# A change to a kernel

A Trainium2 kernel in raw Bass. Each change is traced through the code before it is run; then its result is given, and at the end why.

## The inputs

From the reference program:

~~~python
D_MODEL = 1024
BATCH = 1
SEQ = 1024
DEPTH = 1
PLE_DIM = 256
D_CONF = D_MODEL // 2
D_SC = D_MODEL // 2
N_GROUPS_CONF = 8
N_GROUPS_SC = 8
CONF_KERNEL = 31
SC_KERNEL = 3
FFN_KERNEL = 3
D_FF = 2816
EPS = 1e-6
W_IN_COLS = 2 * D_CONF + 3 * D_SC + 2 * D_MODEL
GRID_W = 64
CTX_LEN = 256
D_MIX = D_MODEL
D_ATTN = D_MIX // 2
D_POOL = D_MIX - D_ATTN
MLA_HEADS = 4
QK_NOPE_DIM = 128
QK_ROPE_DIM = 64
QK_HEAD_DIM = QK_NOPE_DIM + QK_ROPE_DIM
V_HEAD_DIM = D_ATTN // MLA_HEADS
Q_LORA_RANK = 256
KV_LORA_RANK = 128
ROPE_AXIS_DIM = QK_ROPE_DIM // 2
ROPE_BASE = 10000.0
POOL_WINDOWS = (2, 4, 8, 16)
POOL_GROUPS = len(POOL_WINDOWS)
POOL_GROUP_DIM = D_POOL // POOL_GROUPS
Q_BLOCK = 128
NORM_EPS = 1e-6
OFF_CQ = 0
OFF_CKV = OFF_CQ + Q_LORA_RANK
OFF_KR = OFF_CKV + KV_LORA_RANK
OFF_GA = OFF_KR + QK_ROPE_DIM
OFF_PIN = OFF_GA + D_ATTN
OFF_GP = OFF_PIN + D_POOL
D_IN_PROJ = OFF_GP + D_POOL
_drawn_inputs = setup_inputs
def setup_inputs(seed=0):
    out = dict(first_inputs(seed))
    for name, value in second_inputs(seed + 1).items():
        if name != "x":
            out[name + "_2"] = value
    return out
def setup_inputs(seed=0):
    import zlib
    import numpy as np
    out = dict(_drawn_inputs(seed))
    spreads = {}
    factors = {'b_gate': 8.0,
     'conv_a_b': 4.79,
     'ln_a_g': 3.21,
     'ln_a_b': 8.0,
     'conv_f_b': 6.214,
     'g_ple': 7.987,
     'ctx_2': 8.0,
     'c_ctx_2': 8.0,
     'b_mod_2': 5.488,
     'norm_g_2': 3.107,
     'q_lora_g_2': 8.0,
     'w_uq_2': 4.478,
     'kv_lora_g_2': 8.0,
     'q_norm_g_2': 8.0,
     'k_norm_g_2': 8.0,
     'pool_scale_2': 4.412}
    for name, (base, spread) in spreads.items():
        noise = np.random.default_rng([zlib.crc32(name.encode()), seed]).standard_normal(out[name].shape)
        drawn = base * np.exp(spread * noise) if base else spread * noise
        out[name] = __import__('jax').numpy.asarray(drawn.astype(out[name].dtype))
    for name, factor in factors.items():
        out[name] = (out[name] * factor).astype(out[name].dtype)
    return out
~~~

## The kernel

This version passes the check below. Parts that the changes do not touch are left out, as marked.

~~~python
import concourse.bass as bass
from concourse import mybir
from contextlib import ExitStack
F32 = mybir.dt.float32
F32R = mybir.dt.float32r
ALU = mybir.AluOpType
ACT = mybir.ActivationFunctionType
AX = mybir.AxisListType
P = 128
S = 1024
D = 1024
KD = D // P
H = 512
# ... lines 14 to 16 left out
DFF = 2816
NF = DFF // P
NDC = 6
PAIRS = NF - 2
# ... lines 21 to 23 left out
NKEY = S + CTX
KT = NKEY // P
HEADS, NOPE, ROPE, VD = 4, 128, 64, 128
QH = NOPE + ROPE
# ... lines 28 to 33 left out
ROWS = [
    [("conv_a_w", 124), ("conv_a_b", 4)],
    [("b_gate", 16), ("ln_a_g", 4), ("ln_a_b", 4), ("conv_b_w", 12), ("g_ffn", 8), ("conv_f_b", 22),
     ("g_ple", 8), ("g_final", 8), ("norm_g_2", 8), ("b_mod_2", 24), ("q_lora_g_2", 2),
# ... lines 38 to 40 left out
COL = {}
for _b, _bin in enumerate(ROWS):
    _at = _b * P
    for _name, _n in _bin:
        COL[_name] = _at
# ... lines 46 to 75 left out
def ds(i, n=1):
    return bass.ds(i, n)
def build_program(nc, A, out, ydram, fdram):
# ... lines 79 to 103 left out
    ones = at("ones", [P, P], F32, o_c + 512)
    tab = at("tab", [P, 3 * P], F32, o_c + 1024)
    small = at("small", [P, 128], F32, o_c + 2560)
    cs = at("silu_c", [P, KD, 2], F32, o_c + 3072)
    mod_sb = at("mod_sb", [P, 24, 2], F32, o_c + 3200)
    rotm = at("rotm", [ROPE, ROPE], F32, o_c + 3392)
# ... lines 110 to 144 left out
    cosb = at("cosb", [ROPE, S], F32, o_xah)
    sinb = at("sinb", [ROPE, S], F32, o_xah + KB4)
# ... lines 147 to 152 left out
    krot = at("k_rot", [ROPE, NKEY], F32, o_r + 27648)
    ckvT = at("ckv_t", [P, NKEY], F32, o_t)
    krT = at("kr_t", [ROPE, NKEY], F32, o_t + 5120)
    sqkr = at("sq_kr", [ROPE, NKEY], F32, o_t + 10240)
# ... lines 157 to 172 left out
    sqk = at("sq_head", [P, NKEY], F32, o_xbh + 53248)
    qwork = at("q_rope_work", [P, S], F32, o_xbh + 58368)
# ... lines 175 to 182 left out
    PS = nc.alloc_psum_tensor("ps", [P, 4096], F32)
    ST, SC, MODB = 2048, 3584, 3072
    sems = {}
    def sem(name):
        if name not in sems:
            sems[name] = nc.alloc_semaphore(name)
        return sems[name]
# ... lines 190 to 195 left out
    def col(name, k, p=P):
        return tab[0:p, COL[name] + k:COL[name] + k + 1]
    def dcol(name, k):
        return tab[:, ds(k + COL[name])]
    def tile(x, k, a=0, b=1024):
        if isinstance(k, int):
            return x[:, k, a:b]
        return x[:, ds(k), a:b].rearrange("p o n -> p (o n)")
# ... lines 204 to 214 left out
    def wsum_part(r):
        return wsum[:, r, H:S]
    def comb_source(u, n):
        return raw_part(u, {0: 0, 1: 1, 6: 3}[n]) if n in (0, 1, 6) else wsum_part({2: 1, 3: 2, 4: 0, 5: 3}[n])
    def comb_source_ready(engine, q, u, n):
        if n == 0:
            engine.wait_ge(sem(f"st_raw{u % 2}"), q * 128 + 64 * (u // 2 + 1))
        elif n in (2, 3, 5):
            engine.wait_ge(sem("st_sum"), q * 16 + (4 * u + {2: 2, 3: 3, 5: 4}[n]))
# ... lines 224 to 229 stand in the diff
        return slice(H * (n % 2), H * (n % 2 + 1)), n // 2
    def free(job):
        return pair_free[job.slot], job.half() + 1
    def settle(engine):
        engine.wait_ge(sem("consts_in"), 48)
    def sync_program(sp):
        def load(slab, dst_cols, src, first=False):
            if not first:
                sp.wait_ge(split_done, slab.val(-1))
            sp.dma_start(dst_cols, src).then_inc(raw_in[slab.slot], 16)
        def slab8(slab, w, c, first=False):
            load(slab, raw[:, slab.slot, :].rearrange("p (k n) -> p k n", n=P),
                 w[:, ds(c, P)].rearrange("(k p) n -> p k n", p=P), first)
        def slabk(slab, w, kts, c, n=P, r0=0):
            load(slab, raw[:, slab.slot, 0:kts * n].rearrange("p (k n) -> p k n", n=n),
                 w[ds(r0, kts * P), ds(c, n)].rearrange("(k p) n -> p k n", p=P))
        w_in, w_up, w_down = A["w_in"][0], A["w_up"][0], A["w_down"][0]
        L = Lin(SLABS["glu"])
        def x_rows(t, n, arrived):
            sp.dma_start(xn[:, t:t + n, :], A["x"][0, t * P:(t + n) * P, :].rearrange("(t p) f -> p t f", p=P)).then_inc(sem(arrived), 16)
        x_rows(0, 1, "load_in0")
        sp.dma_start(gbc[:, :], A["g_mix"][0:1, :].to_broadcast([P, D])).then_inc(sem("consts_in"), 16)
# ... lines 252 to 268 left out
        def x_columns(u, m):
            to = xcols[u][:, m, :] if isinstance(m, int) else xcols[u][:, ds(m), :].rearrange("p o n -> p (o n)")
            sp.dma_start(to.rearrange("p (t f) -> p t f", f=P),
                         A["x"][0, :, ds(m * P + u * 4 * P, P)].rearrange("(t p) f -> p t f", p=P)).then_inc(sem(f"load_in{u}"), 16)
        for name, c, w2, a, b, off in (("mix_b", 3584, A["w_b_out"][0], 0, 3, 5), ("mix_b", 3584, A["w_b_out"][0], 3, 8, -3),
                                       ("mix_a", 2560, A["w_a_out"][0], 0, 2, 0), ("mix_a", 2560, A["w_a_out"][0], 2, 6, 0),
                                       ("mix_a", 2560, A["w_a_out"][0], 6, 8, 0)):
# ... lines 276 to 284 left out
        with sp.Fori(0, KD // 2) as q:
            for u in range(2):
                slab8(Lin(SLABS["wo"] + u, 2, q), A["w_o"][0], q * (2 * P) + u * P)
# ... lines 288 to 290 left out
        def comb_raw(i, u, tile_col):
            for r in range(4):
                sp.dma_start(raw_part(u, r).rearrange("p (k n) -> p k n", n=P),
                             w_up[H * (r % 2):H * (r % 2 + 1), ds(tile_col + DFF * (r // 2), P)].rearrange("(k p) n -> p k n", p=P)
                             ).then_inc(sem(f"st_raw{u % 2}"), 16)
        def f_store(src, t):
            sp.wait_ge(sem("f_ready"), t + 1)
            to = fdram[t] if isinstance(t, int) else fdram[ds(t, 1)].rearrange("o p n -> (o p) n")
            sp.dma_start(to, src[:, 0:S]).then_inc(sem("f_out"), 16)
# ... lines 300 to 316 left out
        with sp.Fori(0, (PAIRS - 2) // 2) as q:
# ... lines 318 to 321 left out
        sp.wait_ge(sem("st_split"), 7 * (PAIRS - 1))
        down_slab(0, 0)
        down_slab(0, 1)
        f_store(T[1], NF - 2)
        sp.wait_ge(sem("f_out"), 16 * (NF - 1))
        sp.wait_ge(sem("st_done"), 4 + 7 * PAIRS - 3)
        f_load(0)
        sp.wait_ge(sem("st_done"), 4 + 7 * PAIRS)
        sp.dma_start(cstage[:, :, :], A["ctx_2"][0].rearrange("(t p) f -> p t f", p=P)).then_inc(sem("ctx_p_in"), 16)
        sp.dma_start(pstage[:, :, :], A["p"][0, 0].rearrange("(t p) f -> p t f", p=P)).then_inc(sem("ctx_p_in"), 16)
# ... lines 332 to 341 stand in the diff
                    sp.wait_ge(sem("f_out"), 16 * NF)
                f_load({7: 3, 11: 4, 19: 5}[n])
        for u in range(2):
            slabk(Lin(SLABS["w_ple"] + u), A["w_ple"][0], 2, u * H, H)
        with sp.Fori(0, KD // 2) as q:
            for u in range(2):
                slab8(Lin(SLABS["ple"] + u, 2, q), A["w_ple_gate"][0], q * (2 * P) + u * P)
        w2 = A["w_in_2"][0]
        L = Lin(SLABS["mla_in"])
# ... lines 351 to 353 left out
        sp.dma_start(cosb[:, :], A["rope_cos"]).then_inc(sem("rope_in"), 16)
        sp.dma_start(sinb[:, :], A["rope_sin"]).then_inc(sem("rope_in"), 16)
# ... lines 356 to 366 left out
        for u in range(2):
            slab = Lin(SLABS["w_pool"] + u)
            load(slab, raw[:, slab.slot, 0:2 * P].rearrange("p (g n) -> p g n", n=P),
                 A["w_pool_2"][0, 2 * u:2 * u + 2].rearrange("g p n -> p g n"))
        for n, gq in enumerate(GROUPS):
            slab8(Lin(SLABS["pool"] + n), w2, OFF_GP + gq * P)
        w_kv, w_q = A["w_ukv_2"][0], A["w_uq_2"][0]
# ... lines 374 to 392 left out
        sp.dma_start(csq[:, :], A["rope_q"]).then_inc(sem("rope_in"), 16)
# ... lines 394 to 396 left out
        slab8(L, A["w_out_2"][0], 0)
        slab8(L + 1, A["w_out_2"][0], P)
# ... lines 399 to 402 left out
        for m in range(2, 8):
            slab8(L + m, A["w_out_2"][0], m * P)
# ... lines 405 to 410 left out
    def pool_program(pool, n_slabs):
        def split(slab, first=False, lag=0, hi=None, lo=None, n=1024):
# ... lines 413 to 420 left out
            nc.gpsimd.tensor_tensor(small[:, 106 + slab.slot:107 + slab.slot], ones[:, 0:1], ones[:, 0:1], ALU.mult)
# ... lines 422 to 441 left out
        for begin, end, lag in ((2, SLABS["ffn"] + 4, 0), (SLABS["ple"], SLABS["w_pool"], 0),
                                (SLABS["pool"], SLABS["heads"], 0),
                                (SLABS["out"] + 2, n_slabs, 0)):
            if begin == SLABS["ple"]:
                comb_token_lo(0)
                comb_token_lo(1)
                with pool.Fori(0, PAIRS // 4) as q:
# ... lines 449 to 452 left out
                pool.wait_ge(sem("st_done"), 4 + 7 * PAIRS - 2)
                split(L)
                f_low(0)
                pool.wait_ge(sem("st_done"), 4 + 7 * PAIRS)
# ... lines 457 to 462 left out
                for u in range(2):
                    cols = slice(u * H, u * H + H)
# ... lines 465 to 469 left out
            if begin == SLABS["out"] + 2:
# ... lines 471 to 477 left out
                for h in range(HEADS):
                    for t in range(8):
                        pool.wait_ge(sem("rs"), 8 * h + t + 1)
# ... lines 481 to 489 left out
    def tensor_program(pe):
        mm = nc.tensor.matmul
        def split_products(dst, whk, wlk, rhk, rlk, first, last, begun=None):
            n = len(dst)
            done = None
            for w, r, f, l in ((whk, rhk, True, False), (whk, rlk, False, False), (wlk, rhk, False, True)):
                for j in range(n):
                    ins = mm(dst[j], w, r[j], start=first and f, stop=last and l)
# ... lines 498 to 502 left out
        def gemm(job, slab, rh, rl, kts, wcol, new_slab=True, n=1024, each_k=None, waited=KD, order=None,
# ... lines 504 to 510 left out
            for n_k, k in enumerate(order):
# ... lines 512 to 515 left out
                if weights is None:
                    w = slice(wcol(k), wcol(k) + P)
# ... lines 518 to 526 left out
        def warm(n, bank=6):
            for _ in range(n):
                mm(PS[:, H * bank:H * (bank + 1)].rearrange("p (t n) -> p t n", n=P), ones[:, :],
                   ident[:, :].unsqueeze(1).to_broadcast([P, 4, P]), start=True, stop=True)
# ... lines 531 to 538 left out
        def column_sums(src, n, at_col, ready, count):
            pe.wait_ge(ready, count)
            for t in range(n):
                last = mm(PS[:, SC + at_col + t:SC + at_col + t + 1], src[:, t * P:(t + 1) * P],
                          ones[:, 0:1], start=True, stop=True)
            last.then_inc(sem("cols_pe"), 1)
        def broadcast(dg, n, count):
            pe.wait_ge(sem("diag"), count)
            d = dg.rearrange("p t n -> p (t n)")
            for a in range(0, n * P, H):
                b = min(a + H, n * P)
                last = mm(PS[:, ST + a:ST + b], ones[:, :], d[:, a:b], start=True, stop=True)
# ... lines 551 to 558 left out
        def glu_half(u, c, ks):
            J, L = Lin(JOBS["glu"] + u), Lin(SLABS["glu"] + u)
            q = slice(H * c, H * (c + 1))
# ... lines 562 to 607 left out
        for a in (0, H):
            last = mm(PS[:, ST + a:ST + a + H], ones[:, :], T[1][:, a:a + H], start=True, stop=True)
# ... lines 610 to 635 left out
            per = 8 // kts
            for m in range(KD):
                if sums is not None and m >= 3:
                    sums(m - 3)
                if between is not None:
                    between(m)
                gemm(J + m, L + m // per, hi, lo, kts, lambda k: k * (P * per) + (m % per) * P, new_slab=m % per == 0,
                     begins=begins if m == 0 else 1, each_k=(sem("f_lo"), 4 * c - 2) if m == 0 else None)
        def mod_columns(g, macs):
# ... lines 645 to 651 stand in the diff
        J, L = Lin(JOBS["ffn"]), Lin(SLABS["ffn"])
        def up_sums(n):
            if n == 6:
                column_sums(rbc, 8, 0, sem("ss_done"), 9)
        def up_scale(n):
            if n == 4:
                broadcast(T[3][:, 0:1024].rearrange("p (t n) -> p t n", n=P), 8, 2)
        gemm(J, L, XBh, XBl, KD, w8, each_k=(sem("fx_lo"), 0), between=up_sums)
        gemm(J + 1, L + 1, XBh, XBl, KD, w8, between=up_scale)
        for k in range(2, 4):
            gemm(J + k, L + k, XBh, XBl, KD, w8)
        def combination(q, u, n):
# ... lines 664 to 673 left out
            else:
                pe.wait_ge(sem("st_read"), q * 40 + (10 * u + (1, 3, 4, 6, 7, 9)[n - 1]))
# ... lines 676 to 681 left out
            for k in range(4):
                w = slice(cols.start + k * P, cols.start + (k + 1) * P)
                for i, (wp, bp) in enumerate(((whi, bh), (whi, bl), (wlo, bh))):
                    last = mm(o, wp[:, s, w], bp[:, k, :], start=k == 0 and i == 0, stop=k == 3 and i == 2)
            last.then_inc(sem("st_done"), 1)
        pe.wait_ge(pair_free[0], (Lin(JOBS["ffn"]) + 4).half())
        with pe.Fori(0, PAIRS // 4) as q:
# ... lines 689 to 696 left out
        pe.wait_ge(sem("st_copied"), PAIRS + 1)
        pe.wait_ge(sem("st_read"), 10 * PAIRS + 4)
        for k in range(4):
# ... lines 700 to 703 left out
            for m in range(2):
                w = slice(k * 2 * P + m * P, k * 2 * P + m * P + P)
# ... lines 706 to 712 left out
        for t in range(2):
            pe.wait_ge(sem("cs_ready"), t + 1)
            transposes(Lin(JOBS["ctx"] + t), [cstage[:, t, k * P:(k + 1) * P] for k in range(KD)])
        for k in range(2):
            pe.wait_ge(sem("ctx_p_in"), 32)
            transposes(Lin(JOBS["p"] + k), [pstage[:, t, k * P:(k + 1) * P] for t in range(8)])
        def columns_due(c):
            def hook(m):
                of = 8 * c + m - 3
# ... lines 722 to 728 stand in the diff
        def square_sums(m):
            pe.wait_ge(sem("fx_sq"), 9 + m)
            for t in range(8):
                last = mm(PS[:, SC + 128 + 8 * m + t:SC + 129 + 8 * m + t], T[1 + 2 * (m % 2)][:, t * P:(t + 1) * P],
                          ones[:, 0:1], start=True, stop=True)
            last.then_inc(sem("cols_pe") if m == KD - 1 else sem("ss_done"), 1)
        def end_sums(n):
            if n in (2, 4):
                square_sums(n // 2 + 5)
        ffn_down(NDC - 1, 3, square_sums)
        def p_product(J, m):
            gemm(J, None, XAh[:, 4:6, :], XAl[:, 4:6, :], 2, lambda k: (k, slice(m * P, m * P + P)), new_slab=False,
# ... lines 741 to 749 left out
        def part_sums(src, at_col, final=False):
            for t in range(8):
                last = mm(PS[:, SC + at_col + t:SC + at_col + t + 1], src[:, t * P:(t + 1) * P], ones[:, 0:1], start=True, stop=True)
# ... lines 753 to 768 left out
        def key_tile(u, k):
            if u == 0:
                pe.wait_ge(sem("h_lo"), k + 2)
            j, w = J + 2 + u, slice(k * P, (k + 1) * P)
# ... lines 773 to 789 left out
        def key_sums(n):
            if n == 4:
                pe.wait_ge(sem("lora_sq"), 4)
                for t in range(KT):
                    mm(PS[:, SC + 32 + t:SC + 33 + t], sqkr[:, t * P:(t + 1) * P], ones[0:ROPE, 0:1], start=True, stop=True)
# ... lines 795 to 808 left out
        for a in (0, H):
            last = mm(PS[0:ROPE, ST + a:ST + a + H], rotm[:, :], krT[:, a:a + H], start=True, stop=True)
# ... lines 811 to 817 left out
        for n, gq in enumerate(GROUPS):
            gemm(J + 2 * n, L + n, XBh, XBl, KD, w8)
            pe.wait_ge(sem("branch2_lo"), n + 1)
            gemm(J + (2 * n + 1), None, XAh[:, 4 + gq:5 + gq, :], XAl[:, 4 + gq:5 + gq, :], 1,
                 lambda k: (gq, slice(0, P)), new_slab=False, weights=(wpoolh, wpooll))
        def three(out, wh, wl, rh, rl, first=True, final=True):
            f = mm(out, wh, rh, start=first, stop=False)
            mm(out, wh, rl, start=False, stop=False)
            return f, mm(out, wl, rh, start=False, stop=final)
        def key_product(h, c):
            w = slice(0, NOPE)
            slot = Lin(SLABS["heads"] + h).slot
            k = slice(H * c, min(H * (c + 1), NKEY))
            first, last = three(PS[:, k], whi[:, slot, w], wlo[:, slot, w], CKh[:, k], CKl[:, k])
            if c == 0:
                first.then_inc(slab_begun, 1)
            return last
# ... lines 835 to 843 stand in the diff
            k0, k1 = ((0, 4), (4, 8), (8, 10))[j]
            if j == 2:
                pe.wait_ge(sem("kbc_read"), 3 * h + 1)
            for k in range(k0, k1):
                o = H * (5 + j % 2) + (k - k0) * P
                last = mm(PS[:, o:o + P], rcp[:, k:k + 1].to_broadcast([P, P]), ident[:, :], start=True, stop=True)
            last.then_inc(sem("kbc"), 1)
        def query_product(h, c, col, at_bank, sums=None):
            slot = Lin(SLABS["heads"] + h).slot
            q = slice(H * c, H * (c + 1))
            for k in range(2):
                w = slice(NOPE + 2 * P * k + col, NOPE + 2 * P * k + col + P)
                o = PS[:, H * (at_bank + c):H * (at_bank + c + 1)]
                mm(o, whi[:, slot, w], CQh[:, k, q], start=k == 0, stop=False)
                if sums is not None:
                    key_sum(sums + 2 * k)
                mm(o, whi[:, slot, w], CQl[:, k, q], start=False, stop=False)
                if sums is not None:
                    key_sum(sums + 2 * k + 1)
                last = mm(o, wlo[:, slot, w], CQh[:, k, q], start=False, stop=k == 1)
# ... lines 864 to 877 left out
        def scores(g, a, k0, k1, sums=None):
            q = slice(P * (2 * (g % 4) + a), P * (2 * (g % 4) + a + 1))
            o = PS[:, NKEY * a + k0:NKEY * a + k1]
            k = slice(k0, k1)
            mm(o, QNh[:, q], KNh[:, k], start=True, stop=False)
            if sums is not None:
                query_sum(sums)
            mm(o, QNh[:, q], KNl[:, k], start=False, stop=False)
            if sums is not None:
                query_sum(sums + 1)
            mm(o, QNl[:, q], KNh[:, k], start=False, stop=False)
            if sums is not None:
                query_sum(sums + 2)
            mm(o, QRs[:, q], KRs[:, k], start=False, stop=False)
            if sums is not None:
                query_sum(sums + 3)
            return mm(o, QRs[:, q], KRl[:, k], start=False, stop=True)
        def pv(g):
# ... lines 896 to 899 left out
            o = PS[:, SC:SC + 2 * P]
            v = slice(VD * (h % 2), VD * (h % 2 + 1))
            for k in range(KT):
                if k % 4 == 0:
                    pe.wait_ge(sem("pt_lo"), 6 * g + 4 + k // 4)
                mm(o, Vh[:, k, v], PTh[:, k, :], start=k == 0, stop=False)
                mm(o, Vh[:, k, v], PTl[:, k, :], start=False, stop=False)
                last = mm(o, Vl[:, k, v], PTh[:, k, :], start=False, stop=k == KT - 1)
# ... lines 908 to 911 left out
        for h in range(HEADS):
# ... lines 913 to 945 left out
            if h % 2 == 0:
                pe.wait_ge(sem("kn_lo"), 3 * h + 3)
                pe.wait_ge(sem("qr_f"), h + 1)
                wv = slice(5 * P, 7 * P)
                for i in range(KT // 2):
                    for k in (2 * i, 2 * i + 1):
                        keys = slice(k * P, (k + 1) * P)
                        o = PS[:, H * (2 + i) + 2 * P * (k % 2):H * (2 + i) + 2 * P * (k % 2 + 1)]
                        mm(o, CKh[:, keys], whi[:, L.slot, wv], start=True, stop=False)
                        mm(o, CKh[:, keys], wlo[:, L.slot, wv], start=False, stop=False)
                        last = mm(o, CKl[:, keys], whi[:, L.slot, wv], start=False, stop=True)
# ... lines 957 to 963 left out
            if h % 2 == 0:
                pe.wait_ge(sem("v_lo"), 5 * (h // 2) + 3)
            scores(g, 0, 1024, 1280)
            scores(g, 1, 0, 256)
            pe.wait_ge(sem("k_rcp"), h + 1)
            if h % 2 == 0:
                pe.wait_ge(sem("v_lo"), 5 * (h // 2 + 1))
            if h:
# ... lines 972 to 981 stand in the diff
            for g in range(4 * h + 1, 4 * h + 4):
                pe.wait_ge(sem("s_read"), 2 * g - 1)
                scores(g, 0, 0, 512)
                if g > 4 * h + 1:
                    turn(g - 1, 0)
                scores(g, 0, 512, 1024)
                if g == 4 * h + 1:
                    turn(g - 1, 0)
                turn(g - 1, 1)
# ... lines 991 to 1025 left out
                last.then_inc(sem("yt_pe"), 1)
    def one(f):
        return f[0], 1
    cqs = at("sq_cq", [P, 2, S], F32, o_xah + 4 * KB4)
    var, sd, rcp = small[:, 0:16], small[:, 16:32], small[:, 32:48]
    ssq, c_ss = small[:, 48:56], small[:, 56:58]
    Gx, Gc, gfn = small[:, 64:72], small[:, 72:80], small[:, 80:88]
    rql, rqs = small[:, 88:96], small[:, 96:104]
    eps_col = small[:, 64:65]
# ... lines 1035 to 1041 stand in the diff
        def root(n, count):
            act.wait_ge(sem("var"), count)
            fn(sd[:, 0:n], var[:, 0:n], ACT.Sqrt).then_inc(sem("sd"), 1)
        act.dma_start(ident[:, :], A["ident"]).then_inc(sem("consts_in"), 16)
        act.dma_start(rotm[:, :], A["rotate"]).then_inc(sem("consts_in"), 16)
        act.wait_ge(sem("consts_set"), 2)
        fn(sd[:, 12:13], ones[:, 0:1], ACT.Sqrt)
        def x_square(t):
            act.wait_ge(*((sem("load_in0"), 16), (sem("load_in1"), 16), (sem("xn_in2"), 16), (sem("load_in0"), 32), (sem("load_in1"), 32))[t if t < 2 else t // 2 + 1])
# ... lines 1051 to 1066 left out
        for b, bin_ in enumerate(ROWS):
            r = 0
            for name, n in bin_:
                src = A[name]
                if name in ("q_norm_g_2", "k_norm_g_2"):
                    act.dma_start(rows[r:r + 1, b, :], src[0:1, 0:P]).then_inc(sem("rows_in"), 16)
                    act.dma_start(rows[r + 1:r + 2, b, 0:ROPE], src[0:1, P:QH]).then_inc(sem("rows_in"), 16)
                    if name == "q_norm_g_2":
                        for u in range(2):
                            act.dma_start(rows[r + 1:r + 2, b, ROPE:P].rearrange("r (a u j) -> r a u j", u=2, j=16)[:, :, u, :],
# ... lines 1077 to 1094 left out
        for k, name in enumerate(("c_2", "c_ctx_2")):
            fn(cs[:, :, k], tab[:, COL[name]:COL[name] + KD], ACT.Silu).then_inc(sem("cs"), 1)
# ... lines 1097 to 1107 left out
        def gate_sigmoid(name, a, b, c0):
            with act.Fori(a, b) as m:
# ... lines 1110 to 1112 left out
                fn(T[0][:, 0:S], pair(J), ACT.Sigmoid, bias=dcol("b_gate", m + c0)).then_inc(*one(free(J)))
# ... lines 1114 to 1125 left out
        for i in range(4):
            act.wait_ge(sem("ln_n"), i + 1)
            fn(conv[:, i, :], conv[:, i, :], ACT.Silu, scale=col("ln_a_g", i), bias=col("ln_a_b", i)).then_inc(sem("a_silu"), 1)
# ... lines 1129 to 1149 left out
        def token_combs(ks):
            act.wait_ge(job_done, JOBS["ffn"])
            for k in ks:
                for to, u in ((2, 0), (1, 1)) if k < 4 else ((3, 0), (0, 1)):
                    fn(tcf[:, to, k % 4, :], R[:, k, H * u:H * (u + 1)], ACT.Copy, scale=col("g_ffn", k)).then_inc(sem("tc_act"), 1)
# ... lines 1155 to 1188 left out
        def comb_out(q, u, final=False):
# ... lines 1190 to 1192 left out
            act.wait_ge(sem("st_read"), q * 40 + (10 * u + 9))
# ... lines 1194 to 1203 left out
            act.wait_ge(sem("st_read"), q * 40 + (10 + 10 * u + 8))
            act.wait_ge(sem("f_out"), t * 16)
            fn(T[1][:, 0:S], T[0][:, 0:S], ACT.Identity, scale=dcol("conv_f_w", t), bias=dcol("conv_f_b", t)).then_inc(sem("fc_tap"), 1)
            if not final:
                weight_hi(q, g + 10)
        with act.Fori(0, PAIRS // 4 - 1) as q:
            for u in range(4):
                comb_out(q, u)
        for u in range(4):
# ... lines 1213 to 1236 stand in the diff
                    act.wait_ge(sem("ctx_p_in"), 32)
                    if t == 0:
                        act.wait_ge(sem("st_read"), 10 * PAIRS + 10)
                    else:
                        act.wait_ge(sem("c_sq"), 1)
                    fn(rbc[:, :], cstage[:, t, :], ACT.Square, accum_out=c_ss[:, t:t + 1]).then_inc(sem("c_sq"), 1)
# ... lines 1243 to 1249 stand in the diff
                    fn(ctxT[:, :, t * P:(t + 1) * P], pair(J).rearrange("p (m n) -> p m n", n=P), ACT.Copy).then_inc(*one(free(J)))
                for k in range(2):
                    J = Lin(JOBS["p"] + k)
                    act.wait_ge(job_done, J.val(1))
                    fn(XAh[:, 4 + k, :], pair(J), ACT.Copy).then_inc(sem("pt_hi"), 1)
        for m in range(KD):
            act.wait_ge(*free(Lin(JOBS["ffn_end"] + m)))
            fn(XBh[:, m, :], R[:, m, :], ACT.Copy, scale=col("g_ple", m)).then_inc(sem("fx_hi"), 1)
            act.wait_ge(sem("mod_pe"), MODG)
# ... lines 1259 to 1265 left out
        for m in range(8):
            fn(ctxT[:, m, :], ctxT[:, m, :], ACT.Identity, scale=Gc[:, m:m + 1], bias=mod_sb[:, m, 1:2]).then_inc(sem("hc_f"), 1)
# ... lines 1268 to 1287 left out
        def rope_out(j, a, b):
            act.wait_ge(job_done, j.val(1))
            fn(sqkr[:, a:b], pair(j, 0, b - a, ROPE), ACT.Square).then_inc(sem("lora_sq"), 1)
            fn(krT[:, a:b], pair(j, 0, b - a, ROPE), ACT.Copy, scale=col("k_norm_g_2", 1, ROPE)).then_inc(*one(free(j)))
# ... lines 1292 to 1294 left out
        for m in range(8):
            act.wait_ge(sem("h_n"), m + 1)
            fn(XBh[:, m, :], hT[:, m, :], ACT.Identity, bias=mod_sb[:, m, 0:1]).then_inc(sem("h_hi"), 1)
# ... lines 1298 to 1326 left out
        for n, gq in enumerate(GROUPS):
# ... lines 1328 to 1333 left out
            act.dma_start(inv[:, :], A["inv_cnt"][gq:gq + 1, :].to_broadcast([P, S])).then_inc(sem("inv_in"), 16)
# ... lines 1335 to 1351 left out
        def exponentials(g, a):
            t = 2 * (g % 4) + a
            act.wait_ge(sem("nbias"), 2 * g + a + 1)
            fn(Pr[a][:, :], Pr[a][:, :], ACT.Exp, scale=rqs[:, t:t + 1], bias=nbias[:, a:a + 1],
               accum_out=rsum4[:, t % 4:t % 4 + 1]).then_inc(sem("p_exp"), 1)
        for h in range(HEADS):
            before = 4 * h - 1
            for c in range(3):
                if h:
                    turned_hi(before, c)
                k = slice(H * c, min(H * (c + 1), NKEY))
                act.wait_ge(sem("kn_pe"), 3 * h + c + 1)
                fn(KNh[:, k], PS[:, k], ACT.Copy, scale=col("k_norm_g_2", 0)).then_inc(sem("kn_hi"), 1)
            for c in range(3):
                k = slice(H * c, min(H * (c + 1), NKEY))
                act.wait_ge(sem("kn_lo"), 3 * h + c + 1)
                fn(sqk[:, k], PS[:, k], ACT.Square).then_inc(sem("kn_sq"), 1)
            if h:
                turned_hi(before, 3)
            else:
                for v in range(2):
                    fn(KRs[ROPE * v:ROPE * (v + 1), :], krot[:, :], ACT.Copy).then_inc(sem("kr_hi"), 1)
            act.wait_ge(sem("rope_pe"), h + 1)
            fn(qwork[ROPE:P, :], PS[0:ROPE, 3 * H:5 * H], ACT.Square).then_inc(sem("qr_sq"), 1)
# ... lines 1376 to 1382 left out
            fn(sqk[:, 0:H], PS[:, 0:H], ACT.Square).then_inc(sem("qn_sq"), 1)
            if h == 0:
                act.wait_ge(sem("kr_lo"), 1)
                fn(KRl[ROPE:P, :], f32(KRl[0:ROPE, :]), ACT.Copy).then_inc(sem("kr_lo"), 1)
# ... lines 1387 to 1389 left out
            fn(QRs[0:ROPE, :], qwork[0:ROPE, :], ACT.Copy).then_inc(sem("qr_hi"), 1)
            act.wait_ge(sem("k_var"), h + 1)
            fn(ksd, kvar, ACT.Sqrt, scale=1.0 / QH, bias=eps_col).then_inc(sem("k_sd"), 1)
            act.wait_ge(sem("qn_lo"), 2 * h + 2)
            fn(sqk[:, H:S], PS[:, H:S], ACT.Square).then_inc(sem("qn_sq"), 1)
# ... lines 1395 to 1426 left out
    def vector_program(dve):
        tt, ts, stt = nc.vector.tensor_tensor, nc.vector.tensor_scalar, nc.vector.scalar_tensor_tensor
        marks = [0]
        steps = [0]
        def link(ins):
            steps[0] += 1
            ins.then_inc(sem("chain"), 1)
            dve.wait_ge(sem("chain"), steps[0])
        def after_all(s, k):
            marks[0] += 1
            c = 58 + marks[0] % 6
            nc.vector.memset(small[:, c:c + 1], 0.0).then_inc(s, k)
        def rstd(n, width, cols, count, roots, dg=None, dcount=None, at_col=0, to=None, src=None):
            dve.wait_ge(sem("cols_pe"), cols)
            ts(var[:, 0:n], PS[:, SC + at_col:SC + at_col + n] if src is None else src, 1.0 / width, EPS, ALU.mult, ALU.add).then_inc(sem("var"), 1)
            dve.wait_ge(sem("sd"), count)
            to = rcp[:, 0:n] if to is None else to
            link(nc.vector.reciprocal(to, sd[:, 0:n]))
            if dg is not None:
                diagonals(dg, n, to)
        def diagonals(dg, n, src):
            tt(dg, ident[:, :].unsqueeze(1).to_broadcast([P, n, P]), src.unsqueeze(2).to_broadcast([P, n, P]),
               ALU.mult).then_inc(sem("diag"), 1)
        nc.vector.memset(rows[:, :, :], 0.0).then_inc(sem("consts_set"), 1)
        nc.vector.memset(ones[:, :], 1.0).then_inc(sem("consts_set"), 1)
# ... lines 1452 to 1454 left out
        def x_rcp(t):
            dve.wait_ge(sem("row_sd"), t + 1)
            nc.vector.reciprocal(rcp[:, t:t + 1], sd[:, t:t + 1]).then_inc(sem("chain"), 1)
            steps[0] += 1
# ... lines 1459 to 1461 left out
        for t in range(9):
            if t < 8:
                dve.wait_ge(sem("chain"), t + 1)
# ... lines 1465 to 1479 left out
        after_all(sem("mod_mac"), 1)
        after_all(sem("mod_read"), 1)
        def tap(i, k, count):
            if k == 0:
                ts(tile(conv, i), tile(gpad, i, 0, S), dcol("conv_a_w", i), dcol("conv_a_b", i),
                   ALU.mult, ALU.add).then_inc(sem("conv_tap"), 1)
            else:
                dve.wait_ge(sem("conv_tap"), count)
                stt(tile(conv, i), tile(gpad, i, k, k + S), dcol("conv_a_w", i + 4 * k), tile(conv, i),
# ... lines 1489 to 1506 stand in the diff
            J = Lin(JOBS["glu"], 2, i)
            dve.wait_ge(*free(J))
            dve.wait_ge(job_done, J.val(2))
            tt(tile(gpad, i, LPAD, LPAD + S), pair(J + 1), T[0][:, 0:S], ALU.mult).then_inc(*one(free(J + 1)))
            dve.wait_ge(*free(J + 1))
        glu_product(0)
        dve.wait_ge(sem("tab_pe"), 1)
        nc.vector.tensor_copy(tab[:, :], PS[:, ST:ST + 3 * P]).then_inc(sem("tab_ready"), 1)
# ... lines 1515 to 1630 left out
        def token_comb(n):
            to, a, b, ready = ((2, 1, 2, 8), (1, 0, 1, 16), (0, 0, 2, 16), (3, 3, 0, 16))[n]
# ... lines 1633 to 1635 left out
            tt(tcf[:, to, :, :], tcf[:, a, :, :], tcf[:, b, :, :], ALU.subtract).then_inc(sem("tc_dve"), 1)
# ... lines 1637 to 1643 left out
        def taps(t):
            for w in range(1, TAPS_F):
                dve.wait_ge(sem("fc_tap"), t * 3 + w)
                stt(T[1][:, 0:S], T[0][:, w:w + S], dcol("conv_f_w", t + NF * w), T[1][:, 0:S],
# ... lines 1648 to 1658 left out
        def first_product(t):
            dve.wait_ge(sem("gelu"), t + 1)
            tt(T[1][:, 0:S], T[1][:, 0:S], T[2][:, 0:S], ALU.mult).then_inc(sem("f_ready"), 1)
        def weight_sums(q, u):
# ... lines 1663 to 1666 left out
            if not isinstance(q, int) or q or u:
# ... lines 1668 to 1674 left out
        def comb_pair(q, u, following):
            t = q * 4 + (u + 2)
            first, second = slice(0, H), slice(H, S)
# ... lines 1678 to 1681 left out
            def step(ins):
                ins.then_inc(sem("st_read"), 1)
            def after(k):
                dve.wait_ge(sem("st_read"), q * 40 + (10 + 10 * u + k))
# ... lines 1686 to 1699 left out
            dve.wait_ge(sem("f_ready"), t)
# ... lines 1701 to 1713 left out
            tt(T[1][:, 0:S], T[1][:, 0:S], T[2][:, 0:S], ALU.mult).then_inc(sem("f_ready"), 1)
# ... lines 1715 to 1717 left out
        after_all(sem("st_read"), 10)
# ... lines 1719 to 1735 left out
        with dve.Fori(0, PAIRS // 4 - 1) as q:
            for u in range(4):
                comb_pair(q, u, (q, u + 1))
        q = PAIRS // 4 - 1
# ... lines 1740 to 1755 left out
        for c in range(NDC - 1):
# ... lines 1757 to 1759 left out
                    dve.wait_ge(sem("pt_hi"), k + 1)
                    tt(XAl[:, 4 + k, :], pair(J), f32(XAh[:, 4 + k, :]), ALU.subtract).then_inc(*one(free(J)))
            for m in range(8):
                down(c, m)
                if mod_rows_at(c, m):
                    for r in mod_rows_at(c, m):
                        g, k = r // 8, r % 8
                        if r == 0:
                            dve.wait_ge(sem("f_out"), 16 * NF)
# ... lines 1769 to 1776 stand in the diff
                dve.wait_ge(job_done, J.val(1))
                tt(R[:, m, :], pair(J), R[:, m, :], ALU.add).then_inc(*one(free(J)))
            if m >= 1:
                dve.wait_ge(sem("fx_hi"), 8 + m)
                stt(XBl[:, m - 1, :], R[:, m - 1, :], col("g_ple", m - 1), f32(XBh[:, m - 1, :]), ALU.mult, ALU.subtract).then_inc(sem("fx_lo"), 1)
        dve.wait_ge(sem("cols_pe"), 3)
        link(nc.vector.tensor_reduce(tmp8, PS[:, SC + 128:SC + 192].rearrange("p (m t) -> p t m", t=8), AX.X, ALU.add))
        rstd(8, D, 3, 3, 3, T[0][:, 0:1024].rearrange("p (t n) -> p t n", n=P), src=tmp8)
        read_mod(MODG - 1)
        dve.wait_ge(sem("mod_read"), 7)
        gfc = tab[:, COL["g_final"]:COL["g_final"] + 8]
        ngc = tab[:, COL["norm_g_2"]:COL["norm_g_2"] + 8]
        link(ts(tmp8b, mod_sb[:, 8:16, 1], 1.0, None, ALU.add))
        tt(Gc, tmp8b, ngc, ALU.mult).then_inc(sem("gx_ready"), 1)
        link(ts(tmp8, mod_sb[:, 8:16, 0], 1.0, None, ALU.add))
# ... lines 1792 to 1822 left out
        link(nc.vector.tensor_reduce(tot, PS[:, SC:SC + 32].rearrange("p (s u t) -> p s t u", s=2, u=2), AX.X, ALU.add))
        ts(var[:, 0:8], tot[:, 0, :], 1.0 / D, EPS, ALU.mult, ALU.add).then_inc(sem("chain"), 1)
        steps[0] += 1
# ... lines 1826 to 1831 left out
        for m in range(9):
            if m < 8:
                stt(hT[:, m, :], R[:, m, :], Gx[:, m:m + 1], PS[:, ST:ST + S], ALU.mult, ALU.mult).then_inc(sem("h_n"), 1)
            if m >= 1:
                dve.wait_ge(sem("h_hi"), m)
                dve.wait_ge(sem("h_n"), m)
                stt(XBl[:, m - 1, :], hT[:, m - 1, :], mod_sb[:, m - 1, 0:1], f32(XBh[:, m - 1, :]),
# ... lines 1839 to 1846 left out
        link(nc.vector.tensor_copy(krc, PS[:, SC + 32:SC + 32 + KT]))
# ... lines 1848 to 1856 left out
        tt(U3[0:ROPE, 0:S], PS[0:ROPE, ST:ST + S], sinb[:, :], ALU.mult).then_inc(sem("krot_mul"), 1)
# ... lines 1858 to 1861 left out
        tt(krot[:, 0:S], krot[:, 0:S], U3[0:ROPE, 0:S], ALU.add).then_inc(sem("krot_done"), 1)
# ... lines 1863 to 1870 left out
        for at_n, gq in enumerate(GROUPS):
# ... lines 1872 to 1874 left out
            for s in range(gq + 1):
# ... lines 1876 to 1880 left out
                if at_n == 0 and s == 1:
                    rstd(8, 256, 6, 6, 5, at_col=16, to=rql)
# ... lines 1883 to 1892 left out
            dve.wait_ge(sem("branch2_hi"), at_n + 1)
            tt(XAl[:, 4 + gq, :], pl[:, :], f32(XAh[:, 4 + gq, :]), ALU.subtract).then_inc(sem("branch2_lo"), 1)
        for at_n, gq in enumerate(GROUPS):
            J = Lin(JOBS["pool"] + 2 * at_n)
            dve.wait_ge(job_done, J.val(2))
            dve.wait_ge(*free(J))
            dve.wait_ge(sem("branch2_lo"), 4 + at_n)
            stt(pl[:, :], pair(J + 1), col("pool_scale_2", gq), sgp[:, :], ALU.mult, ALU.mult).then_inc(sem("pool_ready"), 1)
            after_all(*one(free(J + 1)))
# ... lines 1902 to 1910 stand in the diff
            o = H * (5 + j % 2)
            cols = slice(P * a, P * (a + 1))
            tt(PTl[:, k0:k1, cols], PS[:, o:o + (k1 - k0) * P].rearrange("p (t n) -> p t n", n=P),
               f32(PTh[:, k0:k1, cols]), ALU.subtract).then_inc(sem("pt_lo"), 1)
        def maxima(g, a):
            t = 2 * (g % 4) + a
            dve.wait_ge(sem("s_done"), 2 * g + a + 1)
            if g >= 1:
# ... lines 1919 to 1924 left out
        def inverse(g, a):
            t = 2 * (g % 4) + a
            dve.wait_ge(sem("p_exp"), 2 * g + a + 1)
            nc.vector.reciprocal(rsum4[:, t % 4:t % 4 + 1], rsum4[:, t % 4:t % 4 + 1]).then_inc(sem("rs"), 1)
        def gated(g):
            h, p = g // 4, g % 4
            dve.wait_ge(sem("pv_done"), g + 1)
            part = ga[:, h, :].rearrange("p (q t) -> p t q", t=8)[:, 2 * p:2 * p + 2, :]
            tt(part, PS[:, SC:SC + 2 * P].rearrange("p (t q) -> p t q", t=2), part, ALU.mult).then_inc(sem("o_read"), 1)
        for h in range(HEADS):
            before = 4 * h - 1
            def key_lo(c):
# ... lines 1937 to 1942 stand in the diff
                stt(QNl[:, q], PS[:, q], col("q_norm_g_2", 0), f32(QNh[:, q]), ALU.mult, ALU.subtract).then_inc(sem("qn_lo"), 1)
            if h:
                inverse(before, 1)
                turned_lo(before, 0)
            key_lo(0)
            key_lo(1)
            if h:
                turned_lo(before, 1)
# ... lines 1951 to 1958 left out
            tt(qwork[0:ROPE, :], PS[ROPE:P, 3 * H:5 * H], csq[ROPE:P, :], ALU.mult).then_inc(sem("chain"), 1)
            if h:
                turned_lo(before, 4)
            tt(PS[0:ROPE, 3 * H:5 * H], PS[0:ROPE, 3 * H:5 * H], csq[0:ROPE, :], ALU.mult).then_inc(sem("chain"), 1)
            steps[0] += 2
            if h == 0:
                dve.wait_ge(sem("kr_hi"), 2)
                tt(KRl[0:ROPE, :], krot[:, :], f32(KRs[0:ROPE, :]), ALU.subtract).then_inc(sem("kr_lo"), 1)
            query_lo(0)
            dve.wait_ge(sem("chain"), steps[0])
            tt(qwork[0:ROPE, :], PS[0:ROPE, 3 * H:5 * H], qwork[0:ROPE, :], ALU.add).then_inc(sem("qr_f"), 1)
            if h:
                turned_lo(before, 5)
            dve.wait_ge(sem("ksum_pe"), h + 1)
            tt(kvar, PS[:, SC + 256:SC + 256 + KT], krc, ALU.add).then_inc(sem("k_var"), 1)
# ... lines 1974 to 1981 stand in the diff
                for i in range(KT // 2):
                    dve.wait_ge(sem("v_hi"), 5 * (h // 2) + i + 1)
                    tt(Vl[:, 2 * i:2 * i + 2, :], PS[:, H * (2 + i):H * (3 + i)].rearrange("p (t n) -> p t n", t=2),
                       f32(Vh[:, 2 * i:2 * i + 2, :]), ALU.subtract).then_inc(sem("v_lo"), 1)
            dve.wait_ge(sem("qsum_pe"), h + 1)
            tt(tmp8, PS[:, SC + 272:SC + 280], rql, ALU.mult).then_inc(sem("qf"), 1)
            dve.wait_ge(sem("qf"), h * 4 + 1)
            tt(tmp8, tmp8, rql, ALU.mult).then_inc(sem("qf"), 1)
# ... lines 1990 to 2020 left out
        for m in range(8):
# ... lines 2022 to 2027 left out
            stt(yout[:, m % 2, :], pair(J), mod_sb[:, 16 + m, 0:1], ybuf[:, m, :], ALU.mult, ALU.add).then_inc(sem("yo_ready"), 1)
# ... lines 2029 to 2045 left out
_NAMES = ("x", "p", "g_mix", "w_in", "b_gate", "conv_a_w", "conv_a_b", "ln_a_g", "ln_a_b", "w_a_out", "conv_b_w",
          "w_b_out", "w_o", "g_ffn", "w_up", "conv_f_w", "conv_f_b", "w_down", "g_ple", "w_ple", "w_ple_gate",
          "g_final", "c_2", "ctx_2", "c_ctx_2", "w_mod_2", "b_mod_2", "norm_g_2", "w_in_2", "q_lora_g_2", "w_uq_2",
          "kv_lora_g_2", "w_ukv_2", "q_norm_g_2", "k_norm_g_2", "w_pool_2", "pool_scale_2", "w_out_2")
def shape_constants():
# ... lines 2051 to 2056 left out
    rot = np.zeros((ROPE, ROPE), np.float32)
# ... lines 2058 to 2062 left out
    return {
# ... lines 2064 to 2067 left out
        "rope_q": np.ascontiguousarray(np.concatenate([np.cos(ang), np.sin(ang) * np.where(np.arange(ROPE) % 32 < 16, -1.0, 1.0)], -1)
# ... lines 2069 to 2071 left out
def kernel(**inputs):
# ... lines 2073 to 2076 left out
    arrays, A = {}, {}
    for name, a in [(n, inputs[n]) for n in _NAMES] + list(shape_constants().items()):
        a = np.ascontiguousarray(a)
        arrays[f"in_{name}"] = a
        A[name] = nc.dram_tensor(f"in_{name}", a.shape, mybir.dt.from_np(a.dtype), kind="ExternalInput").ap()
    out = nc.dram_tensor("out_x", (1, S, D), F32, kind="ExternalOutput").ap()
    ydram = nc.dram_tensor("y_scratch", (8, P, S), F32, kind="Internal").ap()
    fdram = nc.dram_tensor("f_scratch", (NF, P, S), F32, kind="Internal").ap()
    build_program(nc, A, out, ydram, fdram)
    r = run_bass_kernel_spmd(nc, [arrays], core_ids=[0])
    return r.results[0]["out_x"]
~~~

## The check

Each version is built for the chip and then run in the instruction-level simulator with its race detector on. The run must end, and the outputs must be finite and agree with the reference within bounds. A version can fail by a data race, a semaphore race, a deadlock, NaN or inf, wrong values, a read of memory that it has not written, or a refusal by the build. The simulator fills memory that was never written with NaN and refuses most reads of bytes that still belong to an earlier tile.

## Change 1, to the kernel above

~~~diff
--- before.py
+++ after.py
@@ -224,6 +224,8 @@
     def mod_rows_at(c, m):
         j = 8 * c + m - 2
         return range(min(48, (7 * j + 4) // 5), min(48, (7 * (j + 1) + 4) // 5)) if j >= 0 else range(0)
+    def mod_macs(r):
+        return 1 + 2 * min(r, 32) + max(r - 32, 0)
     def mod_row_buffer(r):
         return T[3 * (r % 2)][:, H * (r // 2 % 2):H * (r // 2 % 2 + 1)]
     def ring(n):
@@ -332,10 +334,26 @@
         f_load(1)
         down_slab(0, 2)
         f_store(T[1], NF - 1)
+        def mod_rows(rs):
+            for r in rs:
+                if r == 0:
+                    sp.wait_ge(sem("st_read"), 10 * PAIRS + 10)
+                    sp.wait_ge(sem("f_ready"), NF)
+                if r >= 4:
+                    sp.wait_ge(sem("mod_mac"), mod_macs(r - 3))
+                sp.dma_start(mod_row_buffer(r), A["w_mod_2"][0][(r % 8) * P:(r % 8 + 1) * P, (r // 8) * H:(r // 8 + 1) * H]
+                             ).then_inc(sem(f"modw_in{r % 4}"), 16)
+        mod_rows(range(0, 4))
+        issued = [4]
+        def rows_until(j):
+            to = mod_rows_at(j // 8, j % 8).stop + 1
+            mod_rows(range(issued[0], min(48, to)))
+            issued[0] = max(issued[0], to)
         down_slab(0, 3)
         f_load(2)
         for n in range(4, 4 * (NDC - 1) + 2):
             down_slab(n // 4, n % 4)
+            rows_until(2 * n - 3)
             if n in (7, 11, 19):
                 sp.wait_ge(job_done, down_job({7: 0, 11: 1, 19: 3}[n]).val(8))
                 if n == 19:
@@ -645,7 +663,7 @@
             settle(pe)
             pe.wait_ge(sem("mod_mac"), macs)
             for j in range(4):
-                for n in range(2):
+                for n in range(2 if g < 4 else 1):
                     o = SC + 64 + 2 * j + n
                     last = mm(PS[:, o:o + 1], modacc[g % 2][:, n, j * P:(j + 1) * P], ones[:, 0:1], start=True, stop=True)
             last.then_inc(sem("mod_pe"), 1)
@@ -722,7 +740,7 @@
                 for g in range(MODG):
                     if 8 * g + 7 in mod_rows_at(of // 8, of % 8):
                         pe.wait_ge(sem("mod_read"), g + 1)
-                        mod_columns(g, 16 * (g + 1) + 1)
+                        mod_columns(g, mod_macs(8 * g + 8))
             return hook
         for c in range(1, NDC - 1):
             ffn_down(c, between=columns_due(c))
@@ -835,9 +853,7 @@
         def key_sum(t):
             return mm(PS[:, SC + 256 + t:SC + 257 + t], sqk[:, t * P:(t + 1) * P], ones[:, 0:1], start=True, stop=True)
         def query_sum(t):
-            o = PS[:, SC + 272 + t:SC + 273 + t]
-            mm(o, sqk[:, t * P:(t + 1) * P], ones[:, 0:1], start=True, stop=False)
-            last = mm(o, qwork[:, t * P:(t + 1) * P], lower, start=False, stop=True)
+            last = mm(PS[:, SC + 272 + t:SC + 273 + t], sqk[:, t * P:(t + 1) * P], ones[:, 0:1], start=True, stop=True)
             if t == 7:
                 last.then_inc(sem("qsum_pe"), 1)
         def key_scales(h, j):
@@ -972,10 +988,11 @@
                 pe.wait_ge(sem("pt_lo"), 6 * g)
                 pe.wait_ge(sem("o_read"), g)
             key_scales(h, 0)
-            pe.wait_ge(sem("qn_sq"), 2 * h + 2)
+            pe.wait_ge(sem("q_fold"), 2 * h + 1)
             scores(g, 0, 0, 512, 0)
             key_scales(h, 1)
             key_scales(h, 2)
+            pe.wait_ge(sem("q_fold"), 2 * h + 2)
             scores(g, 0, 512, 1024, 4).then_inc(sem("s_done"), 1)
             scores(g, 1, 256, 768)
             scores(g, 1, 768, 1280).then_inc(sem("s_done"), 1)
@@ -1035,7 +1052,6 @@
     mx, nbias = small[:, 104:106], small[:, 108:110]
     tmp8, tmp8b = small[:, 110:118], small[:, 118:126]
     tot = small[:, 110:126].rearrange("p (s t) -> p s t", s=2)
-    lower = small[:, 126:127]
     rsum4, krc, kvar, ksd = small[:, 10:14], small[:, 48:58], small[:, 66:76], small[:, 76:86]
     def scalar_program(act):
         fn = nc.scalar.activation
@@ -1213,24 +1229,8 @@
             comb_out(PAIRS // 4 - 1, u, u == 3)
         f_hi(0, (2, 3))
         gelu(NF - 1)
-        def mod_rows(rs):
-            for r in rs:
-                if r == 0:
-                    act.wait_ge(sem("st_read"), 10 * PAIRS + 10)
-                    act.wait_ge(sem("f_ready"), NF)
-                if r >= 4:
-                    act.wait_ge(sem("mod_mac"), 2 * r - 5)
-                act.dma_start(mod_row_buffer(r), A["w_mod_2"][0][(r % 8) * P:(r % 8 + 1) * P, (r // 8) * H:(r // 8 + 1) * H]
-                              ).then_inc(sem(f"modw_in{r % 4}"), 16)
-        mod_rows(range(0, 4))
-        issued = [4]
-        def rows_until(c, m):
-            to = min(48, mod_rows_at(c, m).stop + 2)
-            mod_rows(range(issued[0], to))
-            issued[0] = max(issued[0], to)
         for c in range(NDC):
             if 1 <= c:
-                rows_until(c - 1, 3)
                 f_hi(c, range(f_tiles(c)))
             if c == 0:
                 for t in range(2):
@@ -1243,7 +1243,6 @@
                 act.wait_ge(sem("row_var"), 9)
                 fn(sd[:, 8:10], var[:, 8:10], ACT.Sqrt).then_inc(sem("row_sd"), 1)
             if c == 1:
-                rows_until(0, 7)
                 for t in range(2):
                     J = Lin(JOBS["ctx"] + t)
                     act.wait_ge(job_done, J.val(1))
@@ -1489,18 +1488,16 @@
                     ALU.mult, ALU.add).then_inc(sem("conv_tap"), 1)
         def read_mod(g):
             dve.wait_ge(sem("mod_pe"), g + 1)
-            if isinstance(g, int):
-                to, bias = mod_sb[:, 4 * g:4 * g + 4, :], tab[:, COL["b_mod_2"] + 4 * g:COL["b_mod_2"] + 4 * g + 4]
-            else:
-                to, bias = mod_sb[:, ds(g * 4, 4), :], tab[:, ds(g * 4 + COL["b_mod_2"], 4)]
-            tt(to, PS[:, SC + 64:SC + 72].rearrange("p (t n) -> p t n", n=2),
-               bias.unsqueeze(2).to_broadcast([P, 4, 2]), ALU.add).then_inc(sem("mod_read"), 1)
+            n = 2 if g < 4 else 1
+            bias = tab[:, COL["b_mod_2"] + 4 * g:COL["b_mod_2"] + 4 * g + 4]
+            tt(mod_sb[:, 4 * g:4 * g + 4, 0:n], PS[:, SC + 64:SC + 72].rearrange("p (t n) -> p t n", n=2)[:, :, 0:n],
+               bias.unsqueeze(2).to_broadcast([P, 4, n]), ALU.add).then_inc(sem("mod_read"), 1)
         def mod_mac(k, n, w, macs, of):
             acc = modacc[of][:, n, :]
             if k == 0:
                 ts(acc, w, cs[:, 0, n:n + 1], None, ALU.mult).then_inc(sem("mod_mac"), 1)
             else:
-                dve.wait_ge(sem("mod_mac"), macs + (2 * k + n - 1))
+                dve.wait_ge(sem("mod_mac"), macs)
                 stt(acc, w, cs[:, k, n:n + 1], acc, ALU.mult, ALU.add).then_inc(sem("mod_mac"), 1)
         N1 = 12
         def glu_product(i):
@@ -1769,8 +1766,8 @@
                         if k == 4 and g:
                             read_mod(g - 1)
                         dve.wait_ge(sem(f"modw_in{r % 4}"), 16 * (r // 4 + 1))
-                        for n in range(2):
-                            mod_mac(k, n, mod_row_buffer(r), 16 * g + 1, g % 2)
+                        for n in range(2 if g < 4 else 1):
+                            mod_mac(k, n, mod_row_buffer(r), mod_macs(r - 1) + n + 1, g % 2)
         for m in range(KD + 1):
             if m < KD:
                 J = Lin(JOBS["ffn_end"] + m)
@@ -1902,9 +1899,7 @@
             dve.wait_ge(sem("branch2_hi"), 4 + at_n + 1)
             tt(XAl[:, 4 + gq, :], pl[:, :], f32(XAh[:, 4 + gq, :]), ALU.subtract).then_inc(sem("branch2_lo"), 1)
         nc.vector.memset(eps_col, EPS).then_inc(sem("chain"), 1)
-        nc.vector.memset(lower[0:ROPE, :], 0.0).then_inc(sem("chain"), 1)
-        nc.vector.memset(lower[ROPE:P, :], 1.0).then_inc(sem("chain"), 1)
-        steps[0] += 3
+        steps[0] += 1
         def turned_lo(g, j):
             a, k0, k1 = ((0, 0, 4), (0, 4, 8), (0, 8, 10), (1, 0, 4), (1, 4, 8), (1, 8, 10))[j]
             dve.wait_ge(sem("pt_hi_"), 6 * g + j + 1)
@@ -1937,6 +1932,10 @@
                 k = slice(H * c, min(H * (c + 1), NKEY))
                 dve.wait_ge(sem("kn_hi"), 3 * h + c + 1)
                 stt(KNl[:, k], PS[:, k], col("k_norm_g_2", 0), f32(KNh[:, k]), ALU.mult, ALU.subtract).then_inc(sem("kn_lo"), 1)
+            def query_fold(c):
+                q = slice(H * c, H * (c + 1))
+                dve.wait_ge(sem("qn_sq"), 2 * h + c + 1)
+                tt(sqk[ROPE:P, q], sqk[ROPE:P, q], qwork[ROPE:P, q], ALU.add).then_inc(sem("q_fold"), 1)
             def query_lo(c):
                 q = slice(H * c, H * (c + 1))
                 dve.wait_ge(sem("qn_hi"), 2 * h + c + 1)
@@ -1974,8 +1973,10 @@
             query_lo(1)
             dve.wait_ge(sem("qr_hi"), h + 1)
             tt(QRs[ROPE:P, :], qwork[0:ROPE, :], f32(QRs[0:ROPE, :]), ALU.subtract).then_inc(sem("qr_lo"), 1)
+            query_fold(0)
             dve.wait_ge(sem("k_sd"), h + 1)
             nc.vector.reciprocal(rcp[:, 0:KT], ksd).then_inc(sem("k_rcp"), 1)
+            query_fold(1)
             if h:
                 gated(before)
             if h % 2 == 0:
~~~

### Trace

1. Hunks in order.
- `mod_macs(r)` is new: a count over semaphore `mod_mac`.
- The SP program gains `mod_rows` and `rows_until`: loads into halves of `T[0]` and `T[3]`, increments `modw_in0..3`, waits on `st_read`, `f_ready` and `mod_mac`.
- `mod_columns` issues one matmul per j for g>=4 (bank 7, SC+64..72), and its count becomes `mod_macs(8*g+8)`.
- `query_sum` becomes one matmul over `sqk`, no longer using `qwork` or `lower`.
- PE waits on the new `q_fold` in place of `qn_sq`, once per half.
- `lower` is removed.
- The ACT program loses `mod_rows` and `rows_until`.
- `read_mod` and `mod_mac` take one column for g>=4, and counts change.
- Two `chain` memsets are removed and `steps` drops to 1.
- `query_fold` on DVE adds `qwork[ROPE:P]` into `sqk[ROPE:P]`.

2. `mod_macs`. `after_all(sem("mod_mac"), 1)` gives 1. Rows 0..31 give two increments each, rows 32..47 one. After rows 0..r-1 the count is 1+2·min(r,32)+max(r-32,0), as the function says. Row 0: 1. Row 32: 65. Row 48: 81.

3. Is a MAC chained to the right predecessor? The argument is `mod_macs(r - 1) + n + 1`. At r=1, n=0 this is 2, row 0's first MAC; at n=1 it is 3, row 0's second. At r=33 it is `mod_macs(32)+1` = 66, row 32's only MAC. At r=47 it is 80, row 46's. At k=0 `ts(acc, ...)` has no wait. It overwrites group g-2's accumulator, but `read_mod(g-2)` ran at row 8(g-1)+4 and waited for `mod_pe` g-1, so PE has finished with it.

4. Buffer reuse. Row r goes into the buffer of row r-4, and SP waits for `mod_macs(r - 3)`, meaning rows 0..r-4 are done. r=4: 3, both MACs of row 0. r=35: 65, row 31. r=36: 66, row 32. Each `modw_in{r % 4}` thus has one load in flight at a time, so the warning that two DMAs sharing a semaphore can satisfy a wait early does not bite.

5. Could the first four loads land on live `T[0]` or `T[3]`, now that ACT's program order no longer precedes them? SP waits for `st_read` 10*PAIRS+10 and `f_ready` NF. ACT's `fc_tap` read of `T[0]` precedes the taps, the gelu and the product that raises `f_ready`. `f_hi(0, (2, 3))` came earlier on ACT; its body is left out, so its source is not claimed here. At the other end, ACT writes `T[1 + 2*(m%2)]` squares only after `act.wait_ge(sem("mod_pe"), MODG)`, by which time every row has been consumed.

6. Does SP deadlock, now that row loads stand between slab loads? `rows_until(2n-3)` uses j' = 2n-5.
- n=4: j'=3, range(5,6), to=7; rows 4, 5, 6 issue. Row 6 waits for row 2, which belongs to job 3, slab 1, long issued.
- n=5: j'=5, range(7,9), to=10; rows 7, 8, 9. Row 9 needs row 5, job 5, slab 2.
- In general the last row is (7(j'+1)+4)//5, and four less is (7j'-9)//5, at most in the job of j'-2, that is job 2n-5, slab n-3.
- n=18: j'=31, to=46. n=19: j'=33, stop 48; rows 46 and 47. Row 47 needs row 43 (j'=30, job 32, slab 16). Later ranges are empty.

7. The opposite direction: does `down_slab(n)` block on a job whose rows are not issued? Before slab n, rows for jobs up to 2n-5 are out. `load` waits for the previous split in the slot. The two columns `small[:, 106 + slab.slot]` before `nbias` at 108 suggest two slots, so it waits for slab n-2, whose split needs PE roughly past slab n-4, jobs up to 2n-7, or begun on 2n-6. PE's hook at job 2n-6 needs rows of job 2n-9. All lie below 2n-5.

8. `f_load` waits at n=7, 11, 19 are on jobs 7, 15, 31, with rows issued to jobs 11, 19, 35 just before. The body of `f_load` is left out; `f_load(2)` sits before rows 4 and up, and nothing printed ties it to job 4 or later.

9. The one-column groups. Groups 4 and 5 fill `mod_sb[:, 16:24, 0]`. Column 1 is read as `mod_sb[:, 8:16, 1]` for `Gc` and `mod_sb[:, m, 1:2]` for m<8; `yout` reads `mod_sb[:, 16 + m, 0:1]`. No printed line reads the unwritten column. PE writes SC+64+2j and `read_mod` takes `[:, :, 0:n]`, the same columns. The last hook, c=4, m=6, gives of=35, j'=33, which holds row 47, so group 5 is summed. `read_mod` is called with Python ints in every printed place.

10. Query sums. The old sum was all of `sqk` plus partitions 64..127 of `qwork`. The fold adds those into `sqk[64:128]` and the matmul sums 128 partitions: equal up to rounding. Both SBUF inputs and the output start at partition 64, one quadrant, so the VectorE different-quadrant hang condition on the Trainium skill's VectorE page does not arise.

11. Is `qwork[ROPE:P]` ready at the fold? ACT writes it with `qr_sq` before the `qn_sq` Squares in its own order; the skill states ScalarE's queue is strict FIFO, and DVE waits for `qn_sq` 2h+c+1. DVE only writes `qwork[0:ROPE]` afterwards. The next head's ACT writes to `sqk` and `qwork` follow `kn_pe`, raised by PE after its query sums, which follow `q_fold` 2h+2.

12. The weaker first wait: PE starts `scores(g, 0, 0, 512, 0)` at `q_fold` 2h+1 rather than `qn_sq` 2h+2. It writes bank 0. ACT's Square of `PS[:, 0:H]` is covered by `qn_sq` 2h+1; DVE's `query_lo` reads precede the fold in DVE order. Bank 1 is written only after `q_fold` 2h+2, which waited for ACT's Square of bank 1.

13. Did the old wait also cover `KRl[ROPE:P]`, which ACT writes after the first Square at h=0? It did. DVE now waits for `qr_hi` h+1 before `query_fold(0)`, and ACT raises `qr_hi` after the `KRl` copy, so the order survives. `QRs[ROPE:P]` is written by DVE just before the fold.

14. Cycle among PE, DVE, ACT? `query_fold(1)` needs `qn_sq` 2h+2, which needs `k_var` and `qn_lo` 2h+2, both raised earlier on DVE. It precedes `gated(before)` and the V loop, on which PE waits; ACT's printed path to that Square needs nothing PE does later.

15. `query_sum` columns 0..3 use `sqk[:, 0:512]` after fold 0 and 4..7 after fold 1. `steps[0] += 1` matches the single remaining memset.

16. Weighing: no fault is found. The riskiest new access is PE writing bank 0 after `q_fold` 2h+1; the wait for `qn_sq` 2h+1 in `query_fold(0)` covers ACT's Square of that bank. Residual doubt lies in the unseen bodies of `f_load` and `f_hi`. A pass is forecast.

Verdict before the run: it passes the check (chance of passing: 84 in 100).

### Result

The version passed the check. It also gave the right result on a Trainium2 chip.

## Why change 1 passed

A near version failed with a data race:

~~~text
RaceCondition: Single-core race (core 0)
READ(mod_acc_0_85) without proper synchronization with prior op WRITE(mod_acc_0_85) which is DVE instruction #659, but this READ is only synchronized with DVE instructions through #656.
Prior Instruction I-12454 : DVE TensorScalarPtr wait:S[modw_in0]>=16 out=[dt.float32@mod_acc_0_85_set:[[1024, 128], [1, 512]]] in=[dt.float32@t0_64_set:[[1040, 128], [1, 512]], dt.float32@silu_c_61_set:[[16, 128], [1, 1]]] op0=AluOpType.mult reverse0=False op1=AluOpType.bypass reverse1=False apply_transpose=False is_tensor_scalar_addr=False is_scalar_tensor_tensor=False is_tensor_tensor_scan=False negate_second_output=False  update:S[mod_mac]++1
[cut]
~~~

From that version to this one:

~~~diff
--- before.py
+++ after.py
@@ -1768,5 +1768,5 @@
                         dve.wait_ge(sem(f"modw_in{r % 4}"), 16 * (r // 4 + 1))
                         for n in range(2 if g < 4 else 1):
-                            mod_mac(k, n, mod_row_buffer(r), mod_macs(r - 1) + n, g % 2)
+                            mod_mac(k, n, mod_row_buffer(r), mod_macs(r - 1) + n + 1, g % 2)
         for m in range(KD + 1):
             if m < KD:
~~~

The easiest place to break is the accumulator chain. `mod_mac` reads and rewrites `acc`, and its wait now takes the whole count from the caller. `after_all(sem("mod_mac"), 1)` already stands for one increment, so at row 1 the first MAC must wait for 2 and the second for 3. `mod_macs(r - 1) + n + 1` gives 2 and 3. At row 33 it gives 66, and at row 47 it gives 80, each being the previous row's single MAC.

The near version's `mod_macs(r - 1) + n` gives 1 at row 1, which `after_all` meets alone. The message names the write: a `TensorScalarPtr` into `mod_acc_0` with `modw_in0` >= 16, which is row 0's first MAC. It does not name the reader; row 1's first MAC is likely. Being "only synchronized" through #656, the read is unordered with #659. The old kernel's `macs + (2 * k + n - 1)` with `16 * g + 1` also gave 2 there.

The rule is in the message and the VectorE page: program order on that engine does not make a read after a write safe. That page measured one intervening DVE op as removing the staleness; row 1 has one, but row 39, which `mod_rows_at` puts in the same step as row 38, would have none in the near version. The near version on a chip is not run.

The trace in hindsight. The forecast was right. Step 3 decided it: its 2 and 3 at row 1, 66 at row 33 and 80 at row 47 recount correctly, and the near version breaks exactly that count. Step 7's two slots are a guess from column numbers. Step 8 leaves `f_load(2)` unseen, step 5 leaves the body of `f_hi`, and step 11 leans on ScalarE's FIFO queue as completion order and on a `kn_pe` increment in left-out lines. The pass settles for the simulator that SP does not deadlock and that the unseen `f_load` and `f_hi` raise no race; the chip run gave the right result.

To carry over. When an accumulation chain's wait count is rewritten as a closed form, evaluate it at the first chained row and where the increments per row change, counting any increment raised before the loop. A count one too low leaves a VectorE read unordered with the write it needs.
